# A change to a kernel

A Trainium2 kernel in raw Bass. Each change is traced through the code before it is run; then its result is given, and at the end why.

## The inputs

From the reference program:

~~~python
D_MODEL = 1024
BATCH = 1
SEQ = 256
DEPTH = 2
N_META = 16
GRID_W = 64
NORM_EPS = 1e-6
SC_WIDTH = D_MODEL // 2
SC_KERNEL = 3
GLA_HEADS = 4
GLA_DV = (D_MODEL // 2) // GLA_HEADS
GLA_DK = GLA_DV // 2
GLA_GATE_RANK = 16
GLA_GATE_TAU = 16.0
GLA_CHUNK = 64
MIX_SPLIT_SIZES = [SC_WIDTH] * 3 + [GLA_HEADS * GLA_DK] * 2 + [GLA_HEADS * GLA_DV] * 2 + [GLA_GATE_RANK] * 2
MIX_IN = sum(MIX_SPLIT_SIZES)
ATT_HEAD_DIM = 64
ATT_HEADS = D_MODEL // ATT_HEAD_DIM
ATT_KV_HEADS = 4
ATT_GROUP = ATT_HEADS // ATT_KV_HEADS
ATT_BLOCK = 128
ROPE_THETA = 10000.0
ATT_IN = ATT_HEADS * ATT_HEAD_DIM + 2 * ATT_KV_HEADS * ATT_HEAD_DIM
MOE_GROUPS = 4
MOE_EXPERTS_PER_GROUP = 8
N_EXPERTS = MOE_GROUPS * MOE_EXPERTS_PER_GROUP
MOE_TOP_K = 2
MOE_D_FF = 256
N_EVEN = (DEPTH + 1) // 2
N_ODD = DEPTH // 2
kernel_name = "hybrid_conv_gla_axialgqa_hmoe_encoder"
_drawn_inputs = setup_inputs
def setup_inputs(seed: int = 0) -> dict:
    key = jax.random.key(seed)
    ks = jax.random.split(key, 24)
    nrm = lambda k, shape, scale: jax.random.normal(k, shape, jnp.float32) * scale
    gain = lambda k, shape: 1.0 + 0.02 * jax.random.normal(k, shape, jnp.float32)
    D = D_MODEL
    return {
        "x": nrm(ks[0], (BATCH, SEQ, D), 1.0),
        "meta_tokens": nrm(ks[1], (N_META, D), 1.0),
        "norm_mix": gain(ks[2], (DEPTH, D)),
        "norm_ffn": gain(ks[3], (DEPTH, D)),
        "norm_final": gain(ks[4], (D,)),
        "sc_w_in": nrm(ks[5], (N_EVEN, D, MIX_IN), D ** -0.5),
        "sc_conv_w": nrm(ks[6], (N_EVEN, SC_KERNEL, SC_WIDTH), SC_KERNEL ** -0.5),
        "gla_w_gate_fwd": nrm(ks[7], (N_EVEN, GLA_GATE_RANK, GLA_HEADS * GLA_DK), GLA_GATE_RANK ** -0.5),
        "gla_b_gate_fwd": nrm(ks[8], (N_EVEN, GLA_HEADS * GLA_DK), 0.1),
        "gla_w_gate_bwd": nrm(ks[9], (N_EVEN, GLA_GATE_RANK, GLA_HEADS * GLA_DK), GLA_GATE_RANK ** -0.5),
        "gla_b_gate_bwd": nrm(ks[10], (N_EVEN, GLA_HEADS * GLA_DK), 0.1),
        "gla_norm_w": gain(ks[11], (N_EVEN, GLA_DV)),
        "sc_w_out": nrm(ks[12], (N_EVEN, SC_WIDTH + GLA_HEADS * GLA_DV, D), (SC_WIDTH + GLA_HEADS * GLA_DV) ** -0.5),
        "att_w_in": nrm(ks[13], (N_ODD, D, ATT_IN), D ** -0.5),
        "att_q_norm": gain(ks[14], (N_ODD, ATT_HEAD_DIM)),
        "att_k_norm": gain(ks[15], (N_ODD, ATT_HEAD_DIM)),
        "att_w_out": nrm(ks[16], (N_ODD, ATT_HEADS * ATT_HEAD_DIM, D), (ATT_HEADS * ATT_HEAD_DIM) ** -0.5),
        "moe_w_group": nrm(ks[17], (DEPTH, D, MOE_GROUPS), D ** -0.5),
        "moe_b_group": nrm(ks[18], (DEPTH, MOE_GROUPS), 0.01),
        "moe_w_expert": nrm(ks[19], (DEPTH, D, N_EXPERTS), D ** -0.5),
        "moe_b_expert": nrm(ks[20], (DEPTH, N_EXPERTS), 0.01),
        "moe_w_gate": nrm(ks[21], (DEPTH, N_EXPERTS, D, MOE_D_FF), D ** -0.5),
        "moe_w_up": nrm(ks[22], (DEPTH, N_EXPERTS, D, MOE_D_FF), D ** -0.5),
        "moe_w_down": nrm(ks[23], (DEPTH, N_EXPERTS, MOE_D_FF, D), MOE_D_FF ** -0.5),
    }
def setup_inputs(seed=0):
    import zlib
    import numpy as np
    out = dict(_drawn_inputs(seed))
    spreads = {}
    factors = {'norm_final': 2.876,
     'att_q_norm': 5.905,
     'att_k_norm': 8.0,
     'moe_b_group': 3.386,
     'moe_b_expert': 4.371}
    for name, (base, spread) in spreads.items():
        noise = np.random.default_rng([zlib.crc32(name.encode()), seed]).standard_normal(out[name].shape)
        drawn = base * np.exp(spread * noise) if base else spread * noise
        out[name] = __import__('jax').numpy.asarray(drawn.astype(out[name].dtype))
    for name, factor in factors.items():
        out[name] = (out[name] * factor).astype(out[name].dtype)
    return out
~~~

## The kernel

This version passes the check below. Parts that the changes do not touch are left out, as marked.

~~~python
import concourse.bass as bass
from concourse import mybir
from contextlib import ExitStack
def build_program(nc: bass.Bass, A: dict, out: bass.AP):
    f32 = mybir.dt.float32
    f32r = mybir.dt.float32r
    u32 = mybir.dt.uint32
    i32 = mybir.dt.int32
    ALU = mybir.AluOpType
    ACT = mybir.ActivationFunctionType
    X = mybir.AxisListType.X
    P = 128
    SEQ, D = A["x"].shape[1], A["x"].shape[2]
    NM = A["meta_tokens"].shape[0]
    T = NM + SEQ
    KC = D // P
    TILE_AT = [0, NM, NM + P]
    TILE_N = [NM, P, P]
# ... lines 19 to 21 left out
    G, EPG, F = 4, 8, 256
    EPS = 1e-6
    TAU = 16.0
    W = 512
    NORM_TILES = [[0, 1, 2], [0, 1, 2], [0, 1, 2], [1, 2], [1, 2]]
# ... lines 27 to 29 left out
    NMIX = [len(MIX0_COLS) + 2, len(MIX1_COLS) + 2]
    UNIT = 2048
    RING = 16
    MIX_RING = 8
    MIX_BUFS = 3
    SCRATCH = 15600
    NQ = G * EPG // 4
    SLOTS = 32
# ... lines 38 to 44 left out
    RING_ORDER = [list(range(RING)), [2, 3, 4, 5] + list(range(8, 16)) + [6, 7, 0, 1]]
# ... lines 46 to 48 left out
        same = [64 * (1 if k % 3 == 2 else 2) for k in range(stage % 4, NSTAGE, 4)]
        return sum(same[:stage // 4 + 1]), sum(same)
    ctx = ExitStack()
    with ctx:
        def sb(name, shape, dt=f32):
            return ctx.enter_context(nc.sbuf_tensor(name, shape, dt))
        made = {}
        def sem(name):
            if name not in made:
# ... lines 58 to 64 stand in the diff
            hnT = plain.enter_context(nc.sbuf_tensor("hnT", [P, KC, T], f32))
        slots = [ring[:, i * UNIT:(i + 1) * UNIT] for i in range(RING)]
        mix_lo = [sb(f"mix_lo{i}", [P, UNIT], f32r) for i in range(MIX_RING)]
# ... lines 68 to 72 left out
        hnT_hi = sb("hnT_hi", [P, KC, T], f32r)
        consts = sb("consts", [P, A["consts"].shape[1]])
        rope = sb("rope", [P, 2, 3, 32])
        stats = sb("stats", [P, 5, 4, 3])
        conv_w = sb("conv_w", [P, 3, 4])
        gla_gain = sb("gla_gain", [P, DV])
# ... lines 79 to 84 stand in the diff
        junk = sb("junk", [P, DV])
        att_max = sb("att_max", [P, 32])
        att_sum = sb("att_sum", [P, 32])
        att_rcp = sb("att_rcp", [P, 32])
        turns = ExitStack()
# ... lines 90 to 96 stand in the diff
            n = 1
            for s in shape:
                n *= s
            ap = area[0][:, spent[0]:spent[0] + n]
            spent[0] += n
            assert spent[0] <= area[0].shape[1], spent[0]
            if len(shape) == 2:
                return ap.rearrange("p (a b) -> p a b", a=shape[0])
            if len(shape) == 3:
                return ap.rearrange("p (a b c) -> p a b c", a=shape[0], b=shape[1])
            return ap
        ident = consts[:, 0:128]
# ... lines 109 to 113 left out
        before = consts[:, 640:768]
        ones = consts[:, 768:896]
        iota = consts[:, 896:1024]
# ... lines 117 to 149 left out
        pT = carve(2, 4, P)
        pTm = carve(2, 2, P)
        hstat = carve(4, 48)
# ... lines 153 to 161 stand in the diff
        heT = carve(2, P)
        y = carve(2, W)
        logitsT = carve(1, T)[:, 0, :]
        logits = carve(3, 36)
# ... lines 166 to 171 left out
        pick0 = carve(3, G * EPG)
        pick1 = carve(3, G * EPG)
        chosen = carve(3, G * EPG)
        gates = carve(3, G * EPG)
        key = carve(3, G * EPG)
        load = carve(1, 16)[:, 0, :]
        rstat = carve(8, 4)
        B = [ctx.enter_context(nc.psum_tensor(f"bank{i}", [P, W], f32)) for i in range(8)]
        def chain(eng, name):
            n = [0]
            def link(ins):
                n[0] += 1
                ins.then_inc(sem(name), 1)
                eng.wait_ge(sem(name), n[0])
            return link
        block = ctx.enter_context(nc.Block())
        def upto(n):
            return sum(len(t) for t in NORM_TILES[:n])
        def hnT_count(n):
            return sum(len(t) * (1 if i % 2 else 2) for i, t in enumerate(NORM_TILES[:n]))
# ... lines 192 to 200 left out
        MIX_POOL = [mix_unit(l, 0, 0) + u for l in range(2) for u in range(2 * NMIX[l]) if u % 2 == 0 or (l, u) in ((0, 13), (1, 5), (1, 7))]
        def mix_low_done(l, u):
            n = mix_unit(l, 0, 0) + u
            mine = n in MIX_POOL
# ... lines 205 to 218 left out
        def rotate(link, ops, x, dst, t, tmp):
# ... lines 220 to 227 left out
            link(ops.tensor_tensor(tb[:, :, 32:64], x1, c, ALU.mult))
            ops.tensor_tensor(dst[:, :, 0:HD:2], ta[:, :, 0:32], ta[:, :, 32:64], ALU.subtract)
            link(ops.tensor_tensor(dst[:, :, 1:HD:2], tb[:, :, 0:32], tb[:, :, 32:64], ALU.add))
# ... lines 231 to 236 stand in the diff
            sp.dma_start(h[:, 2, :], A["x"][0, P:2 * P, :]).then_inc(sem("h_in"), 16)
            sp.dma_start(h[0:NM, 0, :], A["meta_tokens"]).then_inc(sem("h_in"), 16)
            sp.dma_start(gain[:, :], A["norm_mix"][0:1, :].broadcast_to([P, D])).then_inc(sem("gain0_in"), 16)
            sp.dma_start(consts[:, 0:P], A["consts"][:, 0:P]).then_inc(sem("ident_in"), 16)
            def mix_block(l, b, half):
                slot = (2 * b + half) % MIX_RING
                dst = slots[slot].rearrange("p (c n) -> p c n", c=4)
                w_in, w_out = (A["sc_w_in"], A["sc_w_out"]) if l == 0 else (A["att_w_in"], A["att_w_out"])
                cols = MIX0_COLS if l == 0 else MIX1_COLS
# ... lines 246 to 251 left out
            def unit(l, i):
                kind, e, half = UNITS[i]
                dst = slots[RING_ORDER[l][i % RING]]
# ... lines 255 to 327 left out
                sp.wait_ge(sem("hn_ready"), upto(4) + i + 1)
# ... lines 329 to 331 left out
        def _(pool):
# ... lines 333 to 343 left out
            with nc.allow_non_contiguous_dma("1536 single elements, once"):
                for t in range(3):
                    pool.dma_start(conv_w[:, t, :], A["sc_conv_w"][0, t, :].rearrange("(c p) -> p c", p=P)).then_inc(sem("gla_params_in"), 16)
            for u in range(0, 2 * NMIX[0], 2):
                if u == 2 * NMIX[0] - 4:
                    pool.wait_ge(sem("feat_hi"), 1)
                    nc.gpsimd.tensor_tensor(hnT_lo[:, 0:4, :], ya[:, :, :], hnT_hi[:, 0:4, :].bitcast(f32), ALU.subtract).then_inc(sem("pool_step"), 1)
# ... lines 351 to 353 left out
            pool.dma_start(qk_gain[:, 0, :], A["att_q_norm"].broadcast_to([P, HD])).then_inc(sem("att_params_in"), 16)
            pool.dma_start(qk_gain[:, 1, :], A["att_k_norm"].broadcast_to([P, HD])).then_inc(sem("att_params_in"), 16)
            pool.dma_start(rope[:, :, :, :], A["rope"].rearrange("p (a t j) -> p a t j", a=2, t=3)).then_inc(sem("att_params_in"), 16)
# ... lines 357 to 362 stand in the diff
                src = [None, A["norm_ffn"][0:1, :], A["norm_mix"][1:2, :], A["norm_ffn"][1:2, :],
                       A["norm_final"].rearrange("(a n) -> a n", a=1)][n]
                pool.wait_ge(sem("hn_ready"), upto(n))
                pool.dma_start(gain[:, :], src.broadcast_to([P, D])).then_inc(sem("gain_in"), 16)
# ... lines 367 to 376 left out
        def wait_h(eng, n, i, steps):
            tiles = len(NORM_TILES[n - 1]) if n else 3
            if n == 0:
                eng.wait_ge(sem("h_in"), 48)
            elif n in (1, 3):
                eng.wait_ge(sem(f"h_mixed{n // 2}"), [3, 2][n // 2] + i + 1)
            else:
                eng.wait_ge(sem(f"h_added{n // 2 - 1}"), steps * NQ * 2 * tiles + (NQ - 1) * 2 * tiles + tiles + i + 1)
        def wait_hnT(eng, n):
            eng.wait_ge(sem("hnT_act"), hnT_count(n + 1))
            eng.wait_ge(sem("hnT_dve"), hnT_count(n + 1))
        @block.scalar
        def _(act):
            link = chain(act, "act_chain")
            def norm(n, steps=None):
                tiles = NORM_TILES[n]
                act.wait_ge(sem("clear"), 1)
                link(nc.scalar.activation(junk[:, 0:3], stats[:, n, 1, :], ACT.Sqrt))
                def root(i):
                    t = tiles[i]
# ... lines 397 to 419 stand in the diff
                at = [x % MIX_RING for x in range(2 * NMIX[0])] if l else []
                at += [x % MIX_RING for x in range(u + 1)]
                act.wait_ge(sem(f"mix_w{at[-1]}"), 16 * at.count(at[-1]))
# ... lines 423 to 428 left out
                nc.scalar.activation(mix_hi[u % MIX_BUFS][:, :], slots[at[-1]], ACT.Copy).then_inc(sem("mix_hi"), 1)
# ... lines 430 to 502 left out
            def ybT_high(i, t):
                n = TILE_N[t]
                act.wait_ge(sem("ybT_ps"), i + 1)
                nc.scalar.activation(hnT_hi[:, 4:8, TILE_AT[t]:TILE_AT[t] + n],
                                     B[OUT_BANK[i]][:, :].rearrange("p (c n) -> p c n", c=4)[:, :, 0:n], ACT.Copy).then_inc(sem("feat_hi"), 1)
# ... lines 508 to 513 left out
            ybT_high(2, 0)
            round_mix(0, 7, 1)
# ... lines 516 to 531 stand in the diff
                        act.wait_ge(sem(f"stage_done{l}"), 3 * base + 3 * q + 2)
# ... lines 533 to 540 stand in the diff
                act.wait_ge(sem("rounds_known"), l + 1)
                more = act.value_load(more_rounds[0:1, l:l + 1], min_val=0, max_val=ROUNDS - 1)
# ... lines 543 to 627 left out
        def _(dve):
            link = chain(dve, "dve_chain")
            def mean_square(n, i):
                t = NORM_TILES[n][i]
                m = TILE_N[t]
                dve.wait_ge(sem("norm_ss"), upto(n) + i + 1)
                nc.vector.tensor_scalar(stats[0:m, n, 1, t:t + 1], stats[0:m, n, 0, t:t + 1], 1.0 / D, EPS, ALU.mult, ALU.add)\
                  .then_inc(sem("norm_var"), 1)
            def scale_tile(n, i):
                t = NORM_TILES[n][i]
                m = TILE_N[t]
                dve.wait_ge(sem("norm_std"), upto(n) + i + 1)
                link(nc.vector.reciprocal(stats[0:m, n, 3, t:t + 1], stats[0:m, n, 2, t:t + 1]))
                if i == 0 and n:
                    dve.wait_ge(sem("gain_in"), 16 * n)
                elif i == 0:
                    dve.wait_ge(sem("gain0_in"), 16)
                nc.vector.scalar_tensor_tensor(hn[0:m, t, :], h[0:m, t, :], stats[0:m, n, 3, t:t + 1], gain[0:m, :],
                                               ALU.mult, ALU.mult).then_inc(sem("hn_ready"), 1)
# ... lines 647 to 649 left out
            def norm(n):
                tiles = len(NORM_TILES[n])
                mean_square(n, 0)
                for i in range(tiles):
                    if i + 1 < tiles:
                        mean_square(n, i + 1)
                    scale_tile(n, i)
# ... lines 657 to 673 stand in the diff
            dve.wait_ge(sem("w_g_in"), 16)
            link(nc.vector.tensor_copy(w_g_hi[:, :, :], w_g_in))
            nc.vector.tensor_tensor(w_g_lo[:, :, :], w_g_in, w_g_hi[:, :, :].bitcast(f32), ALU.subtract).then_inc(sem("clear"), 1)
# ... lines 677 to 761 left out
            def head_norm(i, t):
# ... lines 763 to 768 left out
                for hd in range(HEADS):
                    src = B[OUT_BANK[i] + hd % 2][0:n, (hd // 2) * DV:(hd // 2 + 1) * DV]
                    nc.vector.scalar_tensor_tensor(yb[0:n, t, hd * DV:(hd + 1) * DV], src, oss[0:n, i, 3, hd:hd + 1],
                                                   rs[0:n, t, hd * DV:(hd + 1) * DV], ALU.mult, ALU.mult).then_inc(sem("yb_ready"), 1)
            def ybT_low(i, t):
                n = TILE_N[t]
                dve.wait_ge(sem("feat_hi"), 1 + i + 1)
                at = slice(TILE_AT[t], TILE_AT[t] + n)
                nc.vector.tensor_tensor(hnT_lo[:, 4:8, at], B[OUT_BANK[i]][:, :].rearrange("p (c n) -> p c n", c=4)[:, :, 0:n],
                                        hnT_hi[:, 4:8, at].bitcast(f32), ALU.subtract).then_inc(sem("ybT_ev"), 1)
# ... lines 779 to 782 left out
            head_norm(1, 2)
            head_norm(2, 0)
# ... lines 785 to 790 stand in the diff
                    k = 3 * half + t
                    if k == 2:
                        low_mix(dve, nc.vector, 0, 15)
# ... lines 794 to 814 stand in the diff
                link(last)
                nc.vector.tensor_tensor(expg[:, a:b, :], logits[:, a:b, 0:G], top_g[:, a:b, 0:1].to_broadcast([P, NT, G]),
                                        ALU.subtract).then_inc(sem("gl_shift"), 1)
# ... lines 818 to 836 left out
                for k, dst in ((0, pick0), (1, pick1)):
                    last = nc.vector.tensor_tensor(dst[:, a:b, :], iota32, rstat[:, 1 + k, a:b].unsqueeze(2).to_broadcast([P, NT, G * EPG]), ALU.is_equal)
                link(last)
                nc.vector.tensor_tensor(chosen[:, a:b, :], pick0[:, a:b, :], pick1[:, a:b, :], ALU.add).then_inc(sem("chosen"), 1)
# ... lines 841 to 859 stand in the diff
                dve.wait_ge(sem("gl_exp"), l + 1)
                link(nc.vector.tensor_reduce(rstat[:, 5, a:b], expg[:, a:b, :], X, ALU.add))
# ... lines 862 to 867 left out
                for k, dst in ((0, pick0), (1, pick1)):
                    last = nc.vector.tensor_tensor(dst[:, a:b, :], dst[:, a:b, :], rstat[:, 6 + k, a:b].unsqueeze(2).to_broadcast([P, NT, G * EPG]), ALU.mult)
# ... lines 870 to 878 stand in the diff
                        n = TILE_N[t]
# ... lines 880 to 917 stand in the diff
            transposes_out(2)
            low_mix(dve, nc.vector, 1, 1)
            dve.wait_ge(sem("att_params_in"), 48)
            link(nc.vector.tensor_scalar(qk_gain[:, 0, :], qk_gain[:, 0, :], HD ** -0.5, None, ALU.mult))
            def head_var(sq, first):
                at = slice(first, first + sq.shape[1])
                link(nc.vector.tensor_reduce(hstat[:, 0, at], sq, X, ALU.add))
                nc.vector.tensor_scalar(hstat[:, 1, at], hstat[:, 0, at], 1.0 / HD, EPS, ALU.mult, ALU.add).then_inc(sem("head_var"), 1)
            def head_rstd(sq, first, nth):
                at = slice(first, first + sq.shape[1])
                dve.wait_ge(sem("head_std"), nth)
                nc.vector.reciprocal(hstat[:, 3, at], hstat[:, 2, at]).then_inc(sem("head_rstd"), 1)
# ... lines 930 to 983 left out
            for half in range(2):
                for i in range(2):
                    k = 2 * half + i
                    if k == 1:
                        low_mix(dve, nc.vector, 1, 9)
# ... lines 989 to 996 stand in the diff
        def _(pe):
            mm = nc.tensor.matmul
            def transposes(n):
                for i, t in enumerate(NORM_TILES[n]):
                    m = TILE_N[t]
                    pe.wait_ge(sem("hn_ready"), upto(n) + i + 1)
                    if i == 0:
                        pe.wait_ge(sem("ident_in"), 16)
                    for half in range(2):
                        if i and n % 2:
                            pe.wait_ge(sem(f"hnT_{('act', 'dve')[half]}"), hnT_count(n) + i)
                        elif i:
                            pe.wait_ge(sem("hnT_dve"), hnT_count(n) + 2 * i - 1 + half)
                        for c in range(4):
                            last = nc.tensor.transpose(B[half][:, c * P:c * P + m], hn[0:m, t, 4 * half + c:D:KC], ident[0:m, 0:m])
                        last.then_inc(sem("hnT_ps"), 1)
            def mix_weights(l, b):
                there = [False, False]
                def parts(c, lo, hi):
# ... lines 1016 to 1021 left out
                    cols = slice(c % 4 * W + lo, c % 4 * W + hi)
# ... lines 1023 to 1045 left out
            def token_major(w, t, lo, hi, bank, rows=None, closing=False, at=None):
                n = rows or TILE_N[t]
                at = TILE_AT[t] if at is None else at
# ... lines 1049 to 1114 left out
            def scores(i, t):
                n = TILE_N[t]
                at = TILE_AT[t]
# ... lines 1118 to 1124 left out
            def outputs(i, t):
                n = TILE_N[t]
                at = TILE_AT[t]
                base = OUT_BANK[i]
# ... lines 1129 to 1178 left out
                    token_major(w, t, 0, W, B[2 + 3 * half + t], closing=t == 2)
            def moe(l):
                n = 1 + 2 * l
# ... lines 1182 to 1222 stand in the diff
                    for c in range(2):
                        last = nc.tensor.transpose(B[3][:, c * P:(c + 1) * P], he[:, c:F:2], ident)
                    last.then_inc(sem(f"heT_ps{l}"), 1)
                def down(r, q):
                    pe.wait_ge(sem(f"heT{l}"), r * NQ + q + 1)
                    w = arrived(r, 3 * q + 2)
                    for half in range(2):
                        for c in range(2):
                            for j in range(4):
# ... lines 1232 to 1253 stand in the diff
                    for k in range(nadd):
                        half, t = k // NT, tiles[k % NT]
                        m = TILE_N[t]
                        if k == 0:
                            pe.wait_ge(sem(f"y_act{l}"), r * NQ + q + 1)
                        if k == NT:
                            pe.wait_ge(sem(f"y_dve{l}"), r * NQ + q + 1)
# ... lines 1261 to 1279 stand in the diff
                    with pe.Fori(0, more) as r:
                        pe.wait_ge(sem(f"h_added{l}"), (r + 1) * NQ * nadd)
# ... lines 1282 to 1319 left out
            def att_values(u):
# ... lines 1321 to 1327 left out
                for o in range(2):
                    dst = B[7][64 * o:64 * o + 64, 0:P]
# ... lines 1330 to 1373 left out
    same = s // 64 == c // 64
# ... lines 1375 to 1399 left out
~~~

## The check

Each version is built for the chip and then run in the instruction-level simulator with its race detector on. The run must end, and the outputs must be finite and agree with the reference within bounds. A version can fail by a data race, a semaphore race, a deadlock, NaN or inf, wrong values, a read of memory that it has not written, or a refusal by the build. The simulator fills memory that was never written with NaN and refuses most reads of bytes that still belong to an earlier tile.

## Change 1, to the kernel above

~~~diff
--- before.py
+++ after.py
@@ -58,7 +58,9 @@
                 made[name] = ctx.enter_context(nc.semaphore(name))
             return made[name]
         h = sb("h", [P, 3, D])
-        hn = sb("hn", [P, 3, D])
+        with ExitStack() as plain:
+            hn = plain.enter_context(nc.sbuf_tensor("hn", [P, 3, D], f32))
+        hn_lo = sb("hn_lo", [P, 3, D], f32r)
         gain = sb("gain", [P, D])
         with ExitStack() as plain:
             ring = plain.enter_context(nc.sbuf_tensor("ring", [P, RING * UNIT], f32))
@@ -79,6 +81,8 @@
         qk_gain = sb("qk_gain", [P, 2, HD])
         w_route = [sb(f"w_route{l}", [P, KC, 36]) for l in range(2)]
         b_route = sb("b_route", [P, 2, 36])
+        gainT = sb("gainT", [P, 2, KC])
+        fold = sb("fold", [P, 36])
         idx_g = sb("idx_g", [P, 3, 8], u32)
         idx_e = sb("idx_e", [P, 3, 8], u32)
         more_rounds = sb("more_rounds", [P, 2], i32)
@@ -90,7 +94,9 @@
         hnT_lo = turns.enter_context(nc.sbuf_tensor("hnT_lo", [P, KC, T], f32r))
         mix_hi = [turns.enter_context(nc.sbuf_tensor(f"mix_hi{i}", [P, UNIT], f32r)) for i in range(MIX_BUFS)]
         turns.close()
-        moe_scratch = sb("moe_scratch", [P, 8000])
+        moe_scratch = sb("moe_scratch", [P, KC * T + UNIT])
+        hn_hi = [sb(f"hn_hi{t}", [P, D], f32r) for t in range(3)]
+        sel = sb("sel", [P, 3, 8, SLOTS], f32r)
         spent = [0]
         area = [scratch]
         def carve(*shape):
@@ -153,9 +159,8 @@
         UNIT_OF = [(u // 8, u % 8 // 4, 4 * (u // 8) + u % 4) for u in range(16)]
         spent[0] = 0
         area[0] = moe_scratch
-        xT = carve(KC, P)
-        sel = carve(3, 4, SLOTS)
-        selg = carve(3, 4, SLOTS)
+        xT = hnT[:, :, 0:2 * P]
+        selg = carve(3, 8, SLOTS)
         selgT = carve(1, T)[:, 0, :]
         act_g = carve(1, F)[:, 0, :]
         he = carve(1, F)[:, 0, :]
@@ -231,6 +236,7 @@
         def score_place(i, hd):
             return B[2 + hd][:, 0:2 * P] if i < 2 else B[2 + hd % 2][:, 2 * P * (hd // 2):2 * P * (hd // 2) + 2 * P]
         OUT_BANK = [6, 0, 4]
+        TURN_BANK = [[(0, 1), (2, 3), (0, 1)], [(4, 5), (0, 1)]]
         @block.sync
         def _(sp):
             sp.dma_start(h[:, 1, :], A["x"][0, 0:P, :]).then_inc(sem("h_in"), 16)
@@ -357,6 +363,7 @@
             for l in range(2):
                 pool.dma_start(w_route[l][:, :, 0:G], A["moe_w_group"][l].rearrange("(p c) n -> p c n", c=KC)).then_inc(sem("route_in"), 16)
                 pool.dma_start(w_route[l][:, :, G:36], A["moe_w_expert"][l].rearrange("(p c) n -> p c n", c=KC)).then_inc(sem("route_in"), 16)
+                pool.dma_start(gainT[:, l, :], A["norm_ffn"][l].rearrange("(p c) -> p c", c=KC)).then_inc(sem("route_in"), 16)
                 pool.dma_start(b_route[:, l, 0:G], A["moe_b_group"][l:l + 1, :].broadcast_to([P, G])).then_inc(sem("route_in"), 16)
                 pool.dma_start(b_route[:, l, G:36], A["moe_b_expert"][l:l + 1, :].broadcast_to([P, 32])).then_inc(sem("route_in"), 16)
             for n in range(1, 5):
@@ -397,23 +404,42 @@
                     m = TILE_N[t]
                     act.wait_ge(sem("norm_var"), upto(n) + i + 1)
                     nc.scalar.activation(stats[0:m, n, 2, t:t + 1], stats[0:m, n, 1, t:t + 1], ACT.Sqrt).then_inc(sem("norm_std"), 1)
-                ahead = 0 if n % 2 else 1
-                for i, t in enumerate(tiles):
+                def turned(i, t):
+                    m = TILE_N[t]
+                    act.wait_ge(sem("hnT_ps"), 2 * (upto(n) + i) + 1)
+                    nc.scalar.activation(hnT[:, 0:4, TILE_AT[t]:TILE_AT[t] + m],
+                                         B[TURN_BANK[n // 2][i][0]][:, :].rearrange("p (c n) -> p c n", c=4)[:, :, 0:m], ACT.Copy).then_inc(sem("hnT_act"), 1)
+                def high(i, t):
+                    act.wait_ge(sem("hn_ready"), upto(n) + i + 1)
+                    nc.scalar.activation(hn_hi[t][:, :], hn[:, t, :], ACT.Copy).then_inc(sem("hn_hi"), 1)
+                def squares(i, t):
                     wait_h(act, n, i, steps)
                     m = TILE_N[t]
                     nc.scalar.activation(hn[0:m, t, :], h[0:m, t, :], ACT.Square,
                                          accum_out=stats[0:m, n, 0, t:t + 1]).then_inc(sem("norm_ss"), 1)
-                    if i >= ahead:
-                        root(i - ahead)
-                if ahead:
-                    root(len(tiles) - 1)
+                if n % 2:
+                    last = len(tiles) - 1
+                    for i, t in enumerate(tiles):
+                        squares(i, t)
+                        if i == last:
+                            turned(last - 1, tiles[last - 1])
+                            turned(last, t)
+                        root(i)
+                        if i < last - 1:
+                            turned(i, t)
+                        high(i, t)
+                    return
+                for i, t in enumerate(tiles):
+                    squares(i, t)
+                    if i >= 1:
+                        root(i - 1)
+                root(len(tiles) - 1)
             def transposes_out(n):
                 for i, t in enumerate(NORM_TILES[n]):
                     m = TILE_N[t]
-                    for half in range(1 if n % 2 else 2):
+                    for half in range(2):
                         act.wait_ge(sem("hnT_ps"), 2 * (upto(n) + i) + half + 1)
-                        dst = hnT if n % 2 else hnT_hi
-                        nc.scalar.activation(dst[:, 4 * half:4 * half + 4, TILE_AT[t]:TILE_AT[t] + m],
+                        nc.scalar.activation(hnT_hi[:, 4 * half:4 * half + 4, TILE_AT[t]:TILE_AT[t] + m],
                                              B[half][:, :].rearrange("p (c n) -> p c n", c=4)[:, :, 0:m], ACT.Copy).then_inc(sem("hnT_act"), 1)
             def round_mix(l, b, half):
                 u = 2 * b + half
@@ -516,16 +542,18 @@
             def moe(l):
                 n = 1 + 2 * l
                 norm(n)
-                transposes_out(n)
-                act.wait_ge(sem("gl_shift"), l + 1)
                 tiles = NORM_TILES[n]
                 a, b = tiles[0], tiles[-1] + 1
+                act.wait_ge(sem("logitsT_ps"), l + 1)
+                nc.scalar.activation(logitsT[64:100, TILE_AT[a]:T], B[6][64:100, TILE_AT[a]:T], ACT.Copy).then_inc(sem("logitsT2"), 1)
+                act.wait_ge(sem("gl_shift"), l + 1)
                 nc.scalar.activation(expg[:, a:b, :], expg[:, a:b, :], ACT.Exp).then_inc(sem("gl_exp"), 1)
                 act.wait_ge(sem("top_diff"), l + 1)
                 nc.scalar.activation(rstat[:, 4, a:b], rstat[:, 3, a:b], ACT.Exp).then_inc(sem("top_exp"), 1)
-                def x_out(base, q):
-                    act.wait_ge(sem(f"x_ps{l}"), 2 * base + 2 * q + 1)
-                    nc.scalar.activation(xT[:, 0:4, :], B[0][:, :].rearrange("p (c n) -> p c n", c=4), ACT.Copy).then_inc(sem(f"x_act{l}"), 1)
+                def x_out(base, p):
+                    for k in (0, 2):
+                        act.wait_ge(sem(f"x_ps{l}"), 2 * base + 4 * p + k + 1)
+                        nc.scalar.activation(xT[:, 2 * k:2 * k + 2, :], B[0][:, :].rearrange("p (c n) -> p c n", c=2), ACT.Copy).then_inc(sem(f"x_act{l}"), 1)
                 def one_round(base):
                     x_out(base, 0)
                     for q in range(NQ):
@@ -533,8 +561,8 @@
                         nc.scalar.activation(act_g, B[2][:, 0:F], ACT.Silu).then_inc(sem(f"silu{l}"), 1)
                         act.wait_ge(sem(f"heT_ps{l}"), base + q + 1)
                         nc.scalar.activation(heT[:, :, :], B[3][:, 0:2 * P].rearrange("p (c n) -> p c n", c=2), ACT.Copy).then_inc(sem(f"heT{l}"), 1)
-                        if q + 1 < NQ:
-                            x_out(base, q + 1)
+                        if q % 2 and q + 1 < NQ:
+                            x_out(base, q // 2 + 1)
                         act.wait_ge(sem(f"stage_done{l}"), 3 * base + 3 * q + 3)
                         nc.scalar.activation(y[:, 0, :], B[5][:, :], ACT.Copy).then_inc(sem(f"y_act{l}"), 1)
                 one_round(0)
@@ -657,17 +685,23 @@
             def transposes_out(n):
                 for i, t in enumerate(NORM_TILES[n]):
                     m = TILE_N[t]
-                    if n % 2 == 0:
-                        for half in range(2):
-                            part = slice(4 * half, 4 * half + 4)
-                            dve.wait_ge(sem("hnT_act"), hnT_count(n) + 2 * i + half + 1)
-                            nc.vector.tensor_tensor(hnT_lo[:, part, TILE_AT[t]:TILE_AT[t] + m],
-                                                    B[half][:, :].rearrange("p (c n) -> p c n", c=4)[:, :, 0:m],
-                                                    hnT_hi[:, part, TILE_AT[t]:TILE_AT[t] + m].bitcast(f32), ALU.subtract).then_inc(sem("hnT_dve"), 1)
-                        continue
-                    dve.wait_ge(sem("hnT_ps"), 2 * (upto(n) + i) + 2)
-                    nc.vector.tensor_copy(hnT[:, 4:8, TILE_AT[t]:TILE_AT[t] + m],
-                                          B[1][:, :].rearrange("p (c n) -> p c n", c=4)[:, :, 0:m]).then_inc(sem("hnT_dve"), 1)
+                    for half in range(2):
+                        part = slice(4 * half, 4 * half + 4)
+                        dve.wait_ge(sem("hnT_act"), hnT_count(n) + 2 * i + half + 1)
+                        nc.vector.tensor_tensor(hnT_lo[:, part, TILE_AT[t]:TILE_AT[t] + m],
+                                                B[half][:, :].rearrange("p (c n) -> p c n", c=4)[:, :, 0:m],
+                                                hnT_hi[:, part, TILE_AT[t]:TILE_AT[t] + m].bitcast(f32), ALU.subtract).then_inc(sem("hnT_dve"), 1)
+            def turned(n, i):
+                t = NORM_TILES[n][i]
+                m = TILE_N[t]
+                dve.wait_ge(sem("hnT_ps"), 2 * (upto(n) + i) + 2)
+                nc.vector.tensor_copy(hnT[:, 4:8, TILE_AT[t]:TILE_AT[t] + m],
+                                      B[TURN_BANK[n // 2][i][1]][:, :].rearrange("p (c n) -> p c n", c=4)[:, :, 0:m]).then_inc(sem("hnT_dve"), 1)
+            def low(n, i):
+                t = NORM_TILES[n][i]
+                dve.wait_ge(sem("hn_hi"), (0, 3)[n // 2] + i + 1)
+                return nc.vector.tensor_tensor(hn_lo[:, t, :], hn[:, t, :], hn_hi[t][:, :].bitcast(f32), ALU.subtract)
+            link(nc.vector.memset(hn[:, 0, :], 0.0))
             nc.vector.memset(stats[:, :, :, :].rearrange("p a b c -> p (a b c)"), 1.0).then_inc(sem("clear"), 1)
             nc.vector.memset(z[:, :, :].rearrange("p a b -> p (a b)"), 0.0).then_inc(sem("clear"), 1)
             norm(0)
@@ -785,6 +819,12 @@
             ybT_low(0, 1)
             ybT_low(1, 2)
             ybT_low(2, 0)
+            dve.wait_ge(sem("ident_in"), 16)
+            nc.vector.tensor_tensor(fold[:, :], ident[:, 0:36], ident[:, 64:100], ALU.add).then_inc(sem("w_route"), 1)
+            dve.wait_ge(sem("route_in"), 160)
+            for l in range(2):
+                nc.vector.tensor_tensor(w_route[l][:, :, :], w_route[l][:, :, :], gainT[:, l, :].unsqueeze(2).to_broadcast([P, KC, 36]), ALU.mult)\
+                  .then_inc(sem("w_route"), 1)
             for half in range(2):
                 for t in range(3):
                     n = TILE_N[t]
@@ -794,21 +834,28 @@
                     dve.wait_ge(sem("proj_ps"), PROJ["out0"] + k + 1)
                     hh = h[0:n, t, half * W:(half + 1) * W]
                     nc.vector.tensor_tensor(hh, B[2 + k][0:n, :], hh, ALU.add).then_inc(sem("h_mixed0"), 1)
-                    if half == 1:
+                    if half == 1 and t < 2:
                         norm_tile(1, t)
+                        low(1, t).then_inc(sem("hn_lo"), 1)
             def moe(l):
                 n = 1 + 2 * l
                 tiles = NORM_TILES[n]
                 a, b = tiles[0], tiles[-1] + 1
                 NT = b - a
-                transposes_out(n)
-                dve.wait_ge(sem("route_in"), 128)
+                nc.vector.memset(logitsT[32:64, :], 0.0).then_inc(sem("logitsT_clear"), 1)
+                for i in range(NT - 1):
+                    turned(n, i)
+                mean_square(n, NT - 1)
+                turned(n, NT - 1)
+                scale_tile(n, NT - 1)
+                dve.wait_ge(sem("logitsT_ps"), l + 1)
+                dve.wait_ge(sem("logitsT_clear"), l + 1)
+                nc.vector.tensor_copy(logitsT[0:36, TILE_AT[a]:T], B[6][0:36, TILE_AT[a]:T]).then_inc(sem("logitsT"), 1)
                 link(nc.vector.memset(padded[:, :, :].rearrange("p a b -> p (a b)"), -3.0e38))
-                dve.wait_ge(sem("logitsT_ps"), l + 1)
-                nc.vector.tensor_copy(logitsT[0:36, TILE_AT[a]:T], B[7][0:36, TILE_AT[a]:T]).then_inc(sem("logitsT"), 1)
                 dve.wait_ge(sem("logits_ps"), l + 1)
-                link(nc.vector.tensor_tensor(logits[:, a:b, :], B[6][:, 0:108].rearrange("p (t n) -> p t n", t=3)[:, a:b, :],
-                                             b_route[:, l, :].unsqueeze(1).to_broadcast([P, NT, 36]), ALU.add))
+                for t in tiles:
+                    last = nc.vector.scalar_tensor_tensor(logits[:, t, :], B[4][:, 36 * t:36 * t + 36], stats[:, n, 3, t:t + 1], b_route[:, l, :], ALU.mult, ALU.add)
+                link(last)
                 link(nc.vector.tensor_copy(padded[:, a:b, 0:G], logits[:, a:b, 0:G]))
                 for t in tiles:
                     last = nc.vector.max(top_g[:, t, :], padded[:, t, :])
@@ -841,19 +888,21 @@
                 nc.vector.tensor_tensor(rstat[:, 3, a:b].unsqueeze(2), top_e[:, a:b, 1:2], top_e[:, a:b, 0:1],
                                         ALU.subtract).then_inc(sem("top_diff"), 1)
                 dve.wait_ge(sem("chosen"), l + 1)
+                low(n, NT - 1).then_inc(sem("hn_lo"), 1)
                 dve.wait_ge(sem("rank_ps"), l + 1)
                 link(nc.vector.scalar_tensor_tensor(key[:, a:b, :], B[7][:, 0:96].rearrange("p (t e) -> p t e", t=3)[:, a:b, :], 1.0, chosen[:, a:b, :],
                                                     ALU.add, ALU.mult))
-                slot_no = iota[:, 1:SLOTS + 1].unsqueeze(1).unsqueeze(1).to_broadcast([P, NT, 4, SLOTS])
-                def select(q):
-                    nc.vector.tensor_tensor(sel[:, a:b, :, :], slot_no, key[:, a:b, 4 * q:4 * q + 4].unsqueeze(3).to_broadcast([P, NT, 4, SLOTS]),
+                slot_no = iota[:, 1:SLOTS + 1].unsqueeze(1).unsqueeze(1).to_broadcast([P, NT, 8, SLOTS])
+                def select(p):
+                    nc.vector.tensor_tensor(sel[:, a:b, :, :], slot_no, key[:, a:b, 8 * p:8 * p + 8].unsqueeze(3).to_broadcast([P, NT, 8, SLOTS]),
                                             ALU.is_equal).then_inc(sem(f"sel{l}"), 1)
-                def weigh(base, q):
-                    dve.wait_ge(sem(f"sel{l}"), base + q + 1)
-                    nc.vector.tensor_tensor(selg[:, a:b, :, :], sel[:, a:b, :, :], gates[:, a:b, 4 * q:4 * q + 4].unsqueeze(3).to_broadcast([P, NT, 4, SLOTS]),
+                def weigh(pairs, p):
+                    dve.wait_ge(sem(f"sel{l}"), pairs + p + 1)
+                    nc.vector.tensor_tensor(selg[:, a:b, :, :], sel[:, a:b, :, :].bitcast(f32), gates[:, a:b, 8 * p:8 * p + 8].unsqueeze(3).to_broadcast([P, NT, 8, SLOTS]),
                                             ALU.mult).then_inc(sem(f"selg{l}"), 1)
                 select(0)
-                link(nc.vector.tensor_reduce(load[:, 0:1], B[7][:, 96:128], X, ALU.max))
+                dve.wait_ge(sem("load_ps"), l + 1)
+                link(nc.vector.tensor_reduce(load[:, 0:1], B[5][:, 0:32], X, ALU.max))
                 link(nc.vector.tensor_scalar(load[:, 1:ROUNDS], iota[:, 1:ROUNDS], float(SLOTS), load[:, 0:1], ALU.mult, ALU.is_lt))
                 link(nc.vector.tensor_reduce(load[:, 15:16], load[:, 1:ROUNDS], X, ALU.add))
                 nc.vector.tensor_copy(more_rounds[:, l:l + 1], load[:, 15:16]).then_inc(sem("rounds_known"), 1)
@@ -870,9 +919,10 @@
                 link(last)
                 link(nc.vector.tensor_tensor(gates[:, a:b, :], pick0[:, a:b, :], pick1[:, a:b, :], ALU.add))
                 nadd = 2 * NT
-                def x_out(base, q):
-                    dve.wait_ge(sem(f"x_ps{l}"), 2 * base + 2 * q + 2)
-                    nc.vector.tensor_copy(xT[:, 4:8, :], B[1][:, :].rearrange("p (c n) -> p c n", c=4)).then_inc(sem(f"x_dve{l}"), 1)
+                def x_out(base, p):
+                    for k in (1, 3):
+                        dve.wait_ge(sem(f"x_ps{l}"), 2 * base + 4 * p + k + 1)
+                        nc.vector.tensor_copy(xT[:, 2 * k:2 * k + 2, :], B[1][:, :].rearrange("p (c n) -> p c n", c=2)).then_inc(sem(f"x_dve{l}"), 1)
                 def add_tokens(base, q):
                     for k in range(nadd):
                         half, t = k // NT, tiles[k % NT]
@@ -880,38 +930,38 @@
                         dve.wait_ge(sem(f"sc_ps{l}"), (base + q) * nadd + k + 1)
                         hh = h[0:n, t, half * W:(half + 1) * W]
                         nc.vector.tensor_tensor(hh, B[[7, 4][k % 2]][0:n, :], hh, ALU.add).then_inc(sem(f"h_added{l}"), 1)
-                def one_round(base):
+                def one_round(base, pairs):
                     x_out(base, 0)
-                    weigh(base, 0)
-                    dve.wait_ge(sem(f"selg{l}"), base + 1)
+                    weigh(pairs, 0)
+                    dve.wait_ge(sem(f"selg{l}"), pairs + 1)
                     select(1)
                     for q in range(NQ):
                         dve.wait_ge(sem(f"silu{l}"), base + q + 1)
                         nc.vector.tensor_tensor(he, act_g, B[2][:, F:2 * F], ALU.mult).then_inc(sem(f"he{l}"), 1)
                         if q:
                             add_tokens(base, q - 1)
-                        if q + 1 < NQ:
-                            x_out(base, q + 1)
+                        if q % 2 and q + 1 < NQ:
+                            x_out(base, q // 2 + 1)
                         dve.wait_ge(sem(f"selgT_ps{l}"), base + q + 1)
                         nc.vector.tensor_copy(selgT[:, TILE_AT[a]:T], B[4][:, TILE_AT[a]:T]).then_inc(sem(f"selgT{l}"), 1)
-                        if q + 1 < NQ:
-                            weigh(base, q + 1)
-                        if q + 2 < NQ:
-                            dve.wait_ge(sem(f"selg{l}"), base + q + 2)
-                            select(q + 2)
+                        if q % 2 and q + 1 < NQ:
+                            weigh(pairs, q // 2 + 1)
+                            if q + 3 < NQ:
+                                dve.wait_ge(sem(f"selg{l}"), pairs + q // 2 + 2)
+                                select(q // 2 + 2)
                         dve.wait_ge(sem(f"stage_done{l}"), 3 * base + 3 * q + 3)
                         nc.vector.tensor_copy(y[:, 1, :], B[6][:, :]).then_inc(sem(f"y_dve{l}"), 1)
                     add_tokens(base, NQ - 1)
-                one_round(0)
+                one_round(0, 0)
                 dve.wait_ge(sem("rounds_known"), l + 1)
                 more = dve.value_load(more_rounds[0:1, l:l + 1], min_val=0, max_val=ROUNDS - 1)
                 with dve.If(more > 0):
                     with dve.Fori(0, more) as r:
-                        dve.wait_ge(sem(f"sel{l}"), (r + 1) * NQ)
+                        dve.wait_ge(sem(f"sel{l}"), (r + 1) * (NQ // 2))
                         nc.vector.tensor_scalar(key[:, a:b, :], key[:, a:b, :], -float(SLOTS), None, ALU.add).then_inc(sem(f"key{l}"), 1)
                         dve.wait_ge(sem(f"key{l}"), r + 1)
                         select(0)
-                        one_round((r + 1) * NQ)
+                        one_round((r + 1) * NQ, (r + 1) * (NQ // 2))
                 return more
             moe(0)
             norm(2)
@@ -989,8 +1039,9 @@
                     dve.wait_ge(sem("proj_ps"), PROJ["out1"] + k + 1)
                     hh = h[:, 1 + i, half * W:(half + 1) * W]
                     nc.vector.tensor_tensor(hh, B[k][:, :], hh, ALU.add).then_inc(sem("h_mixed1"), 1)
-                    if half == 1:
+                    if half == 1 and i < 1:
                         norm_tile(3, i)
+                        low(3, i).then_inc(sem("hn_lo"), 1)
             moe(1)
             norm(4)
         @block.tensor
@@ -1182,41 +1233,67 @@
                 tiles = NORM_TILES[n]
                 a, b = tiles[0], tiles[-1] + 1
                 NT = b - a
-                transposes(n)
-                wait_hnT(pe, n)
-                pe.wait_ge(sem("route_in"), 128)
-                for c in range(KC):
-                    last = mm(B[7][0:36, TILE_AT[a]:T], w_route[l][:, c, :], hnT[:, c, TILE_AT[a]:T], start=(c == 0), stop=(c == KC - 1))
-                last.then_inc(sem("logitsT_ps"), 1)
+                NT = b - a
+                def turn(i):
+                    t = tiles[i]
+                    m = TILE_N[t]
+                    wait_h(pe, n, i, None)
+                    if i == 2:
+                        pe.wait_ge(sem("hnT_act"), hnT_count(n) + 1)
+                        pe.wait_ge(sem("hnT_dve"), hnT_count(n) + 1)
+                    for half in range(2):
+                        for c in range(4):
+                            last = nc.tensor.transpose(B[TURN_BANK[l][i][half]][:, c * P:c * P + m], h[0:m, t, 4 * half + c:D:KC], ident[0:m, 0:m])
+                        last.then_inc(sem("hnT_ps"), 1)
+                def route(i):
+                    t = tiles[i]
+                    at = slice(TILE_AT[t], TILE_AT[t] + TILE_N[t])
+                    pe.wait_ge(sem("hnT_act"), hnT_count(n) + i + 1)
+                    pe.wait_ge(sem("hnT_dve"), hnT_count(n) + i + 1)
+                    for c in range(0, KC, 2):
+                        mm(B[6][0:36, at], w_route[l][:, c, :], hnT[:, c, at], start=(c == 0), stop=(c == KC - 2))
+                        last = mm(B[6][64:100, at], w_route[l][:, c + 1, :], hnT[:, c + 1, at], start=(c == 0), stop=(c == KC - 2))
+                    return last
+                for i in range(NT - 1):
+                    turn(i)
+                pe.wait_ge(sem("w_route"), 3)
+                for i in range(NT - 1):
+                    route(i)
+                turn(NT - 1)
+                route(NT - 1).then_inc(sem("logitsT_ps"), 1)
                 pe.wait_ge(sem("logitsT"), l + 1)
+                pe.wait_ge(sem("logitsT2"), l + 1)
                 for t in tiles:
-                    last = nc.tensor.transpose(B[6][:, 36 * t:36 * t + 36], logitsT[0:36, TILE_AT[t]:TILE_AT[t] + P], ident[0:36, 0:36])
+                    cols = slice(TILE_AT[t], TILE_AT[t] + P)
+                    last = mm(B[4][:, 36 * t:36 * t + 36], logitsT[0:100, cols], fold[0:100, :], start=True, stop=True)
                 last.then_inc(sem("logits_ps"), 1)
                 pe.wait_ge(sem("chosen"), l + 1)
                 for t in tiles:
                     for s in range(a, t + 1):
                         m = TILE_N[s]
-                        mm(B[7][:, 32 * t:32 * t + 32], (before if s == t else ones)[0:m, :], chosen[0:m, s, :], start=(s == a), stop=(s == t))
+                        last = mm(B[7][:, 32 * t:32 * t + 32], (before if s == t else ones)[0:m, :], chosen[0:m, s, :], start=(s == a), stop=(s == t))
+                last.then_inc(sem("rank_ps"), 1)
                 for s in tiles:
                     m = TILE_N[s]
-                    last = mm(B[7][:, 96:128], ones[0:m, :], chosen[0:m, s, :], start=(s == a), stop=(s == b - 1))
-                last.then_inc(sem("rank_ps"), 1)
+                    last = mm(B[5][:, 0:32], ones[0:m, :], chosen[0:m, s, :], start=(s == a), stop=(s == b - 1))
+                last.then_inc(sem("load_ps"), 1)
                 nadd = 2 * NT
                 def arrived(r, stage):
                     count, per = landed(stage)
                     pe.wait_ge(sem(f"weights{l}_{stage % 4}"), r * per + count)
                     return [slots[RING_ORDER[l][(4 * stage + j) % RING]] for j in range(4)]
                 def gate_up(r, q):
-                    pe.wait_ge(sem(f"x_act{l}"), r * NQ + q + 1)
                     for half in range(2):
-                        if half:
-                            pe.wait_ge(sem(f"x_dve{l}"), r * NQ + q + 1)
+                        if q % 2 == 0:
+                            pe.wait_ge(sem(f"x_act{l}"), r * NQ + q + half + 1)
+                            pe.wait_ge(sem(f"x_dve{l}"), r * NQ + q + half + 1)
                         w = [unit.rearrange("p (u c n) -> p u c n", u=2, c=4) for unit in arrived(r, 3 * q + half)]
                         for cc in range(4):
                             c = 4 * half + cc
                             for j in range(4):
                                 at = slice(SLOTS * j, SLOTS * j + SLOTS)
-                                last = mm(B[2][at, :], xT[:, c, at], w[j][:, :, cc, :], start=(c == 0), stop=(c == KC - 1))
+                                mine = slice(q % 2 * P + SLOTS * j, q % 2 * P + SLOTS * j + SLOTS)
+                                last = mm(B[2][at, :], xT[:, c, mine], w[j][:, :, cc, :], start=(c == 0), stop=(c == KC - 1))
                         last.then_inc(sem(f"stage_done{l}"), 1)
                 def he_transposes(r, q):
                     pe.wait_ge(sem(f"he{l}"), r * NQ + q + 1)
@@ -1232,22 +1309,27 @@
                                 at = slice(SLOTS * j, SLOTS * j + SLOTS)
                                 last = mm(B[5 + half][at, :], heT[:, c, at], w[j][:, c * D + half * W:c * D + half * W + W], start=(c == 0), stop=(c == 1))
                     last.then_inc(sem(f"stage_done{l}"), 1)
-                def gather(r, q):
-                    pe.wait_ge(sem(f"sel{l}"), r * NQ + q + 1)
-                    for half in range(2):
-                        for c in range(4):
-                            for t in tiles:
-                                m = TILE_N[t]
-                                last = mm(B[half][:, c * P:(c + 1) * P], hn[0:m, t, 4 * half + c:D:KC], sel[0:m, t, :, :].rearrange("p j s -> p (j s)"),
-                                          start=(t == a), stop=(t == b - 1))
+                def gather(r, p, first=False):
+                    pe.wait_ge(sem(f"sel{l}"), r * (NQ // 2) + p + 1)
+                    for k in range(4):
+                        if k >= 2:
+                            pe.wait_ge(sem(f"x_{('act', 'dve')[k % 2]}{l}"), r * NQ + 2 * p + 1)
+                        for cc in range(2):
+                            c = 2 * k + cc
+                            for i, t in enumerate(tiles):
+                                if k == 0 and cc == 0 and first:
+                                    pe.wait_ge(sem("hn_lo"), (0, 3)[l] + i + 1)
+                                picks = sel[:, t, :, :].rearrange("p j s -> p (j s)")
+                                mm(B[k % 2][:, 2 * P * cc:2 * P * cc + 2 * P], hn_hi[t][:, c:D:KC], picks, start=(t == a), stop=False)
+                                last = mm(B[k % 2][:, 2 * P * cc:2 * P * cc + 2 * P], hn_lo[:, t, c:D:KC], picks, start=False, stop=(t == b - 1))
                         last.then_inc(sem(f"x_ps{l}"), 1)
                 def transpose_weights(r, q):
-                    pe.wait_ge(sem(f"selg{l}"), r * NQ + q + 1)
+                    pe.wait_ge(sem(f"selg{l}"), r * (NQ // 2) + q // 2 + 1)
                     if q:
                         pe.wait_ge(sem(f"h_added{l}"), (r * NQ + q) * nadd)
                     for t in tiles[::-1]:
                         m = TILE_N[t]
-                        last = nc.tensor.transpose(B[4][:, TILE_AT[t]:TILE_AT[t] + m], selg[0:m, t, :, :].rearrange("p j s -> p (j s)"), ident[0:m, 0:m])
+                        last = nc.tensor.transpose(B[4][:, TILE_AT[t]:TILE_AT[t] + m], selg[0:m, t, q % 2 * 4:q % 2 * 4 + 4, :].rearrange("p j s -> p (j s)"), ident[0:m, 0:m])
                     last.then_inc(sem(f"selgT_ps{l}"), 1)
                 def scatter(r, q):
                     pe.wait_ge(sem(f"selgT{l}"), r * NQ + q + 1)
@@ -1261,19 +1343,19 @@
                         if k >= 2:
                             pe.wait_ge(sem(f"h_added{l}"), (r * NQ + q) * nadd + k - 1)
                         mm(B[[7, 4][k % 2]][0:m, :], selgT[:, TILE_AT[t]:TILE_AT[t] + m], y[:, half, :], start=True, stop=True).then_inc(sem(f"sc_ps{l}"), 1)
-                def one_round(r):
-                    gather(r, 0)
+                def one_round(r, first=False):
+                    gather(r, 0, first=first)
                     for q in range(NQ):
                         gate_up(r, q)
                         if q:
                             scatter(r, q - 1)
                         he_transposes(r, q)
-                        if q + 1 < NQ:
-                            gather(r, q + 1)
+                        if q % 2 and q + 1 < NQ:
+                            gather(r, q // 2 + 1)
                         transpose_weights(r, q)
                         down(r, q)
                     scatter(r, NQ - 1)
-                one_round(0)
+                one_round(0, first=True)
                 pe.wait_ge(sem("rounds_known"), l + 1)
                 more = pe.value_load(more_rounds[0:1, l:l + 1], min_val=0, max_val=ROUNDS - 1)
                 with pe.If(more > 0):
~~~

### Trace

1. Hunks in order.
- `hn` now opens in a closed `plain`; `hn_lo` (f32r) takes the same bytes.
- `gainT`, `fold` are new. `moe_scratch` becomes 8*272+2048 = 4224 floats, followed by `hn_hi[0..2]` and `sel` (f32r, 3x8x32).
- `xT` becomes `hnT[:, :, 0:256]`; `selg` doubles; `TURN_BANK` is added.
- Pool adds two `gainT` DMAs on `route_in`.
- ACT: `turned`, `high`, reordered odd norms, `logitsT2`, x copies by pairs.
- DVE: `turned`, `low`, `hn` memset, `fold`, scaled `w_route`, logits scaling, paired `select`/`weigh`.
- PE: transposes of raw `h`, two-group routing in B[6], fold matmul in B[4], load in B[5], hi/lo gather by pair.

2. Space. `hnT_lo` is 8704 B and three `mix_hi` are 24576 B, 33280 B in all. The new overlay is 16896+12288+3072 = 32256 B, below that peak. Real growth is `gainT` 64 B plus `fold` 144 B. Known total: h, hn 24576; gain 4096; ring 131072; hnT 8704; consts 4096 if 1024 wide; rope 768; stats 240; conv_w 48; gla_gain, qk_gain, junk 1536; w_route 2304; b_route 288; new 208; idx 192; more_rounds 8; att 384; turns 33280: 211800 B, against about 208 KiB. The placement of `scratch` is left out; its 62400 B fit the ring bytes behind eight `mix_lo` slots. Printed lines give a fit.
Carves in `moe_scratch`: 768+272+256+256+256+1024+272+108 = 3212, plus 384+96+16+32 = 3740. Six left-out lines have 484 floats; their shapes are not printed.

3. Does `hn_hi` overwrite live `mix_hi`? `hn_hi[0]` and `hn_hi[1]` cover `mix_hi[1]`; `hn_hi[2]` and `sel` lie in `mix_hi[2]`. For l=0 the last output block has u=14, 15, buffers 2 and 0; `mix_hi[1]` held u=13, of the first half. `high(0)` waits for `hn_ready`, behind `proj_ps` k=3, so u=13 is finished. `high(2)` follows k=5, so u=14 is finished. For l=1 the units 8 and 9 use buffers 2 and 0, and `hn_hi[1]` again covers only unit 7. Closed in both layers.

4. Does `turned` overwrite `hnT_hi`, which shares bytes with `hnT`, while projections read it? It waits for `hnT_ps`, raised by a PE transpose issued after every projection. The Trainium skill states that matmuls complete in program order. Closed.

5. Turn banks. Output projections for l=0 use B[2+k]. `turn(1)` writes B[2], B[3]; `wait_h` requires `h_mixed0` >= 3+1+1 = 5, so k=0..4 are consumed. `turn(2)` reuses B[0], B[1] after `hnT_act` and `hnT_dve` reach count+1. Routing into B[6] (k=4) follows the 5. B[7] (k=5) is written after `chosen`, later on DVE than k=5. For l=1, `turn(1)` waits for 4 before B[0], B[1]. B[4], B[5] for its first turn follow attention; those lines are left out, but `h_mixed1` >= 3 lies behind the output projection consuming attention's results.

6. Cycle in the new norm order? For n=1: ACT does squares(0), root(0), turned(0), high(0); DVE's `low(1,0)` waits for `hn_hi` 1. `turned(0)` needs PE turn(0), which needs only `h_mixed0` 4 and earlier projections on banks of their own. Then squares(1), root(1), high(1), and DVE goes on to k=5. Last trip: squares(2), turned(1), turned(2). PE's route(1) needs both copies of tile 1; DVE does turned(0), turned(1), then `mean_square`, whose `norm_ss` is already given. PE turn(2) then feeds turned(2), and DVE has raised `norm_var` before it waits there. For n=3: squares(0), root(0), high(0), squares(1), turned(0), turned(1), root(1), high(1). No cycle.
Counts: one `hnT_act` and one `hnT_dve` per odd tile match `hnT_count`; two `hnT_ps` per tile match 2*(upto+i)+1 and +2.

7. `route_in`: five DMAs per layer, two layers, 160. DVE waits for 160 before scaling; PE needs `w_route` 3 = fold + two layers. Can Pool be held by something after DVE's early wait? Its printed loop covers even u up to 14; DVE's u=15 work is separate, and the feature waits precede. Lines 351 to 353 are left out; nothing printed forms a cycle.
Layout: `(p c) -> p c` puts feature 8p+c at [p,c], as `w_route` and `h[..., c:D:KC]` do. Scaling by `stats[..., 3]` in the logits then restores normalization.

8. Routing groups. B[6][0:36] touches quadrants 0,1 and B[6][64:100] quadrants 2,3. In the PSUM page of the Trainium skill, the start flag clears only written quadrants of the bank, so the two interleaved sums are independent; tiles are finished one after another. ACT reads rows 64:100 while DVE reads 0:36: a collision? That page measures different quadrants of one bank as clean. Closed.
The fold matmul reads rows 0:100. Rows 32:64 are zeroed, then 0:36 and 64:100 copied, with `logitsT_clear`, `logitsT`, `logitsT2` waited for. Rows 36:64 are 0, not NaN. `fold` row 64+j has its 1 in column j, so both halves add.

9. Rows 16:128 of tile 0 now enter the gather. `hn[:,0,:]` is memset before `clear`, later writes take only 0:16, so `hn_hi[0]` and `hn_lo` are 0 there. Their `stats` are 1.0 from the memset; their logits come from columns 16:128 of `logitsT`. `sel` is a finite 0 or 1, contributing 0.

10. In-place split: `high` reads `hn` after `hn_ready`; `low` waits for `hn_hi` 1,2,3, then 4,5, and writes the same elements it reads. PE waits for `hn_lo` 1..3, then 4,5. The old `hn` has no printed later reader before the next squares, which waits for `h_added`.

11. Pairs. Each gather gives 4 `x_ps`, 16 per round = 2*NQ. ACT gives 2 `x_act` per pair, 8 per round. gate_up q=0 waits 1 and 2; q=2 waits 3 and 4; q=6 waits 7 and 8; base 8 next round. Chunks: k=0,1 fill c=0..3, k=2,3 fill 4..7, matching the half waits. Gather k=2 waits for `x_act` 2p+1, k=3 for `x_dve`, so the bank is emptied.
`sel`: select(1) follows x_out(0), which waits for all four gather steps, and weigh(0). At q=1: x_out(1), weigh(1), select(2); q=3: x_out(2), weigh(2), select(3); q=5: x_out(3), weigh(3); q=7: nothing. Four `sel` and four `selg`, as `(r+1)*(NQ//2)` expects. weigh(1) overwrites `selg` after `selgT_ps` 2, so both transposes are done. `xT` is rewritten only after the next gather, behind odd gate_up.

12. B[5] load is read before DVE makes `he`; down(0,0) waits through `he` and `heT`. B[4] logits are consumed before `selg`. Closed. Later `mix_hi` writes of l=1 are on ACT after the final `stage_done`, behind all gathers.

13. Legality: gather operands are both f32r, written as f32r; `weigh` bitcasts `sel`; output is 256 columns in one bank, and the second half starts only after the first is complete.

14. No fault found. The riskiest new access is `hn_hi` over `mix_hi`, closed by the buffer numbers in step 3 with `hn_ready` behind `proj_ps`; next is the shared read of B[6], closed by quadrants. What remains is unprinted space and carve shapes. The forecast is a pass.

Verdict before the run: it passes the check (chance of passing: 82 in 100).

### Result

The version passed the check. It also gave the right result on a Trainium2 chip.

## Why change 1 passed

A near version failed with a data race:

~~~text
PsumBankConflict: PSUM bank conflict (core 0): PE WRITE(bank4) and the earlier PE WRITE(bank4) both use PSUM bank 4, partitions 0-31, and nothing orders them: the earlier instruction is PE instruction #928 and engine PE is only synchronized with PE instructions through #927. PSUM collision: two Tensor Engine matmuls from different row tiles (stationary operands at SBUF partitions 0 and 64, tiling mode 64x128) write the same PSUM bank quadrant (partitions 0-127 and 0-127) without ordering. The PE array runs different row tiles of one tiling mode concurrently; on trn2 this is NRT error 1004 (PSUM_COLLISION) at 4 or more fp32 columns per matmul and silently wrong sums at 1-2 columns.
[cut]
~~~

From that version to this one (the hunks that bear on the fault; 6 others are left out):

~~~diff
--- before.py
+++ after.py
@@ -83,4 +83,5 @@
         b_route = sb("b_route", [P, 2, 36])
         gainT = sb("gainT", [P, 2, KC])
+        fold = sb("fold", [P, 36])
         idx_g = sb("idx_g", [P, 3, 8], u32)
         idx_e = sb("idx_e", [P, 3, 8], u32)
@@ -180,5 +181,4 @@
         key = carve(3, G * EPG)
         load = carve(1, 16)[:, 0, :]
-        logitsT2 = carve(1, T)[:, 0, :]
         rstat = carve(8, 4)
         B = [ctx.enter_context(nc.psum_tensor(f"bank{i}", [P, W], f32)) for i in range(8)]
@@ -546,5 +546,5 @@
                 a, b = tiles[0], tiles[-1] + 1
                 act.wait_ge(sem("logitsT_ps"), l + 1)
-                nc.scalar.activation(logitsT2[64:100, TILE_AT[a]:T], B[6][64:100, TILE_AT[a]:T], ACT.Copy).then_inc(sem("logitsT2"), 1)
+                nc.scalar.activation(logitsT[64:100, TILE_AT[a]:T], B[6][64:100, TILE_AT[a]:T], ACT.Copy).then_inc(sem("logitsT2"), 1)
                 act.wait_ge(sem("gl_shift"), l + 1)
                 nc.scalar.activation(expg[:, a:b, :], expg[:, a:b, :], ACT.Exp).then_inc(sem("gl_exp"), 1)
@@ -820,4 +820,6 @@
             ybT_low(1, 2)
             ybT_low(2, 0)
+            dve.wait_ge(sem("ident_in"), 16)
+            nc.vector.tensor_tensor(fold[:, :], ident[:, 0:36], ident[:, 64:100], ALU.add).then_inc(sem("w_route"), 1)
             dve.wait_ge(sem("route_in"), 160)
             for l in range(2):
@@ -841,4 +843,5 @@
                 a, b = tiles[0], tiles[-1] + 1
                 NT = b - a
+                nc.vector.memset(logitsT[32:64, :], 0.0).then_inc(sem("logitsT_clear"), 1)
                 for i in range(NT - 1):
                     turned(n, i)
@@ -847,4 +850,5 @@
                 scale_tile(n, NT - 1)
                 dve.wait_ge(sem("logitsT_ps"), l + 1)
+                dve.wait_ge(sem("logitsT_clear"), l + 1)
                 nc.vector.tensor_copy(logitsT[0:36, TILE_AT[a]:T], B[6][0:36, TILE_AT[a]:T]).then_inc(sem("logitsT"), 1)
                 link(nc.vector.memset(padded[:, :, :].rearrange("p a b -> p (a b)"), -3.0e38))
@@ -1253,5 +1257,5 @@
                 for i in range(NT - 1):
                     turn(i)
-                pe.wait_ge(sem("w_route"), 2)
+                pe.wait_ge(sem("w_route"), 3)
                 for i in range(NT - 1):
                     route(i)
@@ -1262,6 +1266,5 @@
                 for t in tiles:
                     cols = slice(TILE_AT[t], TILE_AT[t] + P)
-                    mm(B[4][:, 36 * t:36 * t + 36], logitsT[0:36, cols], ident[0:36, 0:36], start=True, stop=False)
-                    last = mm(B[4][:, 36 * t:36 * t + 36], logitsT2[64:100, cols], ident[64:100, 64:100], start=False, stop=True)
+                    last = mm(B[4][:, 36 * t:36 * t + 36], logitsT[0:100, cols], fold[0:100, :], start=True, stop=True)
                 last.then_inc(sem("logits_ps"), 1)
                 pe.wait_ge(sem("chosen"), l + 1)
~~~

The easiest place to break was adding the two routing halves, which `B[6]` holds at partitions 0:36 and 64:100. The near version added them on the PE: one matmul with stationary `logitsT[0:36, cols]`, then one with `logitsT2[64:100, cols]`, both into `B[4][:, 36 * t:36 * t + 36]`. Its message names exactly that: "stationary operands at SBUF partitions 0 and 64, tiling mode 64x128", bank 4, #928 unordered after synchronization only through #927. The rule, from the message and the PSUM skill page, is that two row tiles of one tiling mode may not write one bank and quadrant without ordering. Queue order on the PE is not enough.

This version issues one matmul, `logitsT[0:100, cols]` against `fold[0:100, :]`. Its contraction starts at partition 0 and spans past 64, so there is no second row tile. `fold`, the sum of `ident[:, 0:36]` and `ident[:, 64:100]`, does the addition. The gap rows are kept finite by `nc.vector.memset(logitsT[32:64, :], 0.0)`, with `logitsT_clear` ordering it before the copy, and `w_route` >= 3 covers `fold`. The interleaved routing matmuls themselves use all 128 rows and differ only in column tile, which the pages allow.

The kernel before the change wrote the load into `B[7]` before it raised `rank_ps`. This one raises `rank_ps` first and writes the load into `B[5]`, so the DVE can read the ranks in `B[7]` while the PE writes another bank. Where the near version put the load is not printed, and the message shown does not concern it.

The trace in hindsight. The forecast was right. Step 8 decided it: separate quadrants in `B[6]`, zeroed gap rows, and a fold whose rows 64+j add to column j. It never asked about row tiles, the hazard the near run shows; "reads rows 0:100" holds the fact that closes it. Step 12 closed the reuse of `B[5]` but not why the load left `B[7]`. Recounted: 32256 B against 33280 B, 211800 B, 3740 floats with 484 left, waits 5 and 4, 16 `x_ps` per round. Steps 2, 5 and 7 rested partly on left-out lines: `scratch` and carve shapes, attention's banks, Pool's queue. The pass settles space, build and the absence of a hang; the chip run gave the right result too.

To carry over. When a change sums partial results held at different partition offsets by matmuls into one PSUM bank, check the start partition and height of each stationary operand: two row tiles of one tiling mode that write one bank and quadrant need ordering or separate banks, while one contraction spanning both, with the gap rows written, avoids the conflict.
